# A change to a kernel

A Trainium2 kernel in raw Bass. Each change is traced through the code before it is run; then its result is given, and at the end why.

## The inputs

From the reference program:

~~~python
D_MODEL = 1024
BATCH = 1
SEQ = 256
DEPTH = 1
DEC_BATCH = 1
DEC_SEQ = 1024
PAST_LEN = 512
GRID_W = 64
MLA_HEADS = 8
MLA_NOPE = 64
MLA_ROPE = 32
MLA_V = 64
Q_LORA = 768
KV_LORA = 256
ROPE_BASE = 10000.0
Q_BLOCK = 128
HG_HEADS = 4
HG_DK = 128
HG_DV = 128
HG_CHUNK = 32
N_EXPERTS = 16
EC_FACTOR = 2
D_EXPERT = 1024
ALPHA = (2 * DEPTH) ** 0.25
BETA = (8 * DEPTH) ** -0.25
EPS = 1e-6
IN_WIDTHS = (Q_LORA, KV_LORA, MLA_ROPE, HG_HEADS * HG_DK, HG_HEADS * HG_DK, HG_HEADS * HG_DK,
             HG_HEADS * HG_DV, HG_HEADS * HG_DV, D_MODEL, D_MODEL)
IN_W = sum(IN_WIDTHS)
kernel_name = 'hybrid_mla_hgrn2_ec_flow_step'
~~~

The reference program's inputs, by name, type and shape:

~~~text
x_prompt: float32 [1, 256, 1024]
x_sample: float32 [1, 1024, 1024]
c: float32 [1, 1024]
cache_ckv: float32 [1, 1, 512, 256]
cache_kpe: float32 [1, 1, 512, 32]
state_hgrn: float32 [1, 1, 2, 4, 128, 128]
c_ctx: float32 [1024]
w_ada: float32 [1, 1024, 6144]
b_ada: float32 [1, 6144]
w_in: float32 [1, 1024, 5664]
mla_q_norm: float32 [1, 768]
mla_w_uq: float32 [1, 768, 768]
mla_kv_norm: float32 [1, 256]
mla_w_ukv: float32 [1, 256, 1024]
mla_w_o: float32 [1, 512, 1024]
hgrn_gamma: float32 [2, 2, 512]
hgrn_norm: float32 [1, 128]
hgrn_w_o: float32 [1, 512, 1024]
w_out: float32 [1, 1024, 1024]
ln1_g: float32 [1, 1024]
ln1_b: float32 [1, 1024]
moe_w_router: float32 [1, 1024, 16]
moe_w1: float32 [1, 16, 1024, 1024]
moe_w3: float32 [1, 16, 1024, 1024]
moe_w2: float32 [1, 16, 1024, 1024]
ln2_g: float32 [1, 1024]
ln2_b: float32 [1, 1024]
~~~

## The kernel

This version passes the check below. Parts that the changes do not touch are left out, as marked.

~~~python
import concourse.bass as bass
from concourse import mybir
from contextlib import ExitStack
P = 128
D = 1024
DK = D // P
LAT, CTX, PAST = 1024, 256, 512
TOK = LAT + CTX
KEYS = LAT + PAST + CTX
BLK = TOK // P
LBLK, PBLK = LAT // P, PAST // P
HEADS, NOPE, ROPE, VD = 8, 64, 32, 64
QKD = NOPE + ROPE
QL, KVL = 768, 256
QT_, KT_ = QL // P, KVL // P
HG, CHUNK = 4, 32
HLINKS = 2 * 4 + 2 * 20 + 2
CPB = P // CHUNK
EXPERTS = 16
CAPL, CAPC = 2 * LAT // EXPERTS, 2 * CTX // EXPERTS
CAP = CAPL + CAPC
ALPHA = 2.0 ** 0.25
EPS = 1e-6
SCALE = float(QKD) ** -0.5
GRID_W = 64
UNIT = 256
O_CQ, O_CKV, O_KPE = 0, QL, QL + KVL
O_HQ = O_KPE + ROPE
O_HF, O_HB, O_HI, O_HG = (O_HQ + n * HG * P for n in range(1, 5))
O_GA = O_HG + HG * P
O_GB = O_GA + D
TCH = [(0, 512), (512, 512), (1024, 256)]
VROWS = 89
R_BADA, R_C, R_QN, R_KVN, R_HN, R_GAM = 0, 48, 64, 70, 72, 73
class Chain:
    def __init__(self, eng, sem):
        self.eng, self.sem, self.n, self.reg, self.per = eng, sem, 0, None, 0
    def link(self, ins):
        ins.then_inc(self.sem, 1)
        self.n += 1
        self.eng.wait_ge(self.sem, self.n if self.reg is None else self.reg * self.per + self.n)
    def enter(self, reg, per, first=0):
        self.n -= first * per
        self.reg, self.per, self.at = reg, per, self.n
    def leave(self, times):
        assert self.n - self.at == self.per, (self.n - self.at, self.per)
        self.n, self.reg = self.at + times * self.per, None
def flow_step(nc, x_prompt, x_sample, c, cache_ckv, cache_kpe, state_hgrn, c_ctx, w_ada, b_ada, w_in,
# ... lines 49 to 52 left out
    ALU, ACT, AX = mybir.AluOpType, mybir.ActivationFunctionType, mybir.AxisListType
    ctx = ExitStack()
    with ctx:
        def sem(name):
            return ctx.enter_context(nc.semaphore(name))
        WORDS = 53184
        arena = ctx.enter_context(nc.sbuf_tensor("arena", [P, WORDS], F32))
        ps = ctx.enter_context(nc.psum_tensor("ps", [P, 8, 512], F32))
        mod_rows = nc.dram_tensor("mod_rows", [96, P], F32, kind="Internal").ap()
        h2_rows = nc.dram_tensor("h2_rows", [TOK, D], F32, kind="Internal").ap()
        acc_rows = nc.dram_tensor("acc_rows", [TOK, D], F32, kind="Internal").ap()
        def at(off, *dims):
            size = 1
            for d in dims:
                size *= d
            assert off + size <= WORDS, (off, dims)
            v = arena[:, off:off + size]
            if len(dims) == 2:
                v = v.rearrange("p (a b) -> p a b", b=dims[1])
            if len(dims) == 3:
                v = v.rearrange("p (a b c) -> p a b c", b=dims[1], c=dims[2])
            return v
        K0 = 50000
        ident, ones = at(K0, P), at(K0 + 128, P)
        masks = at(K0 + 256, 2, P)
        modv = at(K0 + 512, 2, 48)
        vcol = at(K0 + 608, VROWS + 7)
        scond = at(K0 + 704, DK, 2)
        lb, oml, noml = at(K0 + 720, 2, HG), at(K0 + 728, 2, HG), at(K0 + 736, 2, HG)
        eps = at(K0 + 744, 1)
# ... lines 83 to 85 left out
        hT = at(0, DK, TOK)
# ... lines 87 to 108 left out
        hw = [at(20480 + 1024 * s, DK, P) for s in range(5)]
        hq, hgate = at(25600, TOK), at(26880, TOK)
        kd, bd, ed, ke = ([at(28160 + 5120 * d + 1280 * n, TOK) for d in range(2)] for n in range(4))
        vh, vx = at(38400, BLK, P), at(39680, BLK, CPB, P)
        sring = [at(44800 + P * n, P) for n in range(16)]
        am = [at(o, P) for o in (46848, 46976, 49280, 49408)]
        ket = [at(47104 + P * n, P) for n in range(2)]
        st0, fin = at(47360, 2, P), at(47616, 2, P)
        reset = at(47872, TOK)
        dec = at(49152, 2, TOK // CHUNK)
        oh = at(10240, HG * TOK)
        gw = [at(20480 + 3072 * s, 24, P) for s in range(2)]
        mt = at(26624, DK * TOK)
        wout = at(36864, DK, D)
        gate_a = [at(45056 + 1024 * s, 512) for s in range(2)]
        gate_b = [at(45568 + 1024 * s, 512) for s in range(2)]
        g1b, scb, shb = ([at(2048 * n + 1024 * g, D) for g in range(2)] for n in range(3))
# ... lines 126 to 129 left out
        RQ = 80
# ... lines 131 to 133 left out
        HALFL = LAT // 2
# ... lines 135 to 177 left out
        hp_mm, hp_act, ln_rd, cs_rd, e_rd, hg_rd, vx_rd = (sem(n) for n in (
            "head_proj_matmuls", "head_proj_by_act", "logf_ready", "cumsum_ready", "exp_ready",
            "decayed_ready", "vx_ready"))
        kt_mm, a_mm, u_mm, oo_mm = sem("kend_transposed"), sem("a_matmuls"), sem("u_matmuls"), sem("o_matmuls")
        ket_rd, am_rd, st_rd, u_free, of_ev, ob_ev = (sem(n) for n in (
            "ket_ready", "am_ready", "states_ready", "u_read", "o_fwd_evacuated", "o_bwd_added"))
        sq_rd, hss_mm, hs_read, tail_rd = sem("head_squares"), sem("head_ssq"), sem("head_ssq_read"), sem("head_done")
        gw_in, GW0 = au_in[0:2], 16 * HEADS
        x_in, XIN0, HW0 = xin_in[0:2], 16, 16
        def tokens_in_sem(b):
            return xin_in[b] if b < 5 else hw_in[b - 5]
        def rows_in(b):
            if b < 5:
                return xin_in[b], XIN0 + (16 * (BLK // 2) if b < 2 else 0)
            return hw_in[b - 5], HW0 + 16 * HG
# ... lines 193 to 210 left out
        block = ctx.enter_context(nc.Block())
        def chunk(t, n):
            return t[:, TCH[n][0]:TCH[n][0] + TCH[n][1]]
        W_IN = w_in[0].rearrange("(k p) n -> p k n", p=P)
        W_ADA = w_ada[0].rearrange("(k p) n -> p k n", p=P)
        W_UQ = w_uq[0].rearrange("(k p) n -> p k n", p=P)
        W_UKV = w_ukv[0].rearrange("(k p) n -> p k n", p=P)
        HCOLS = (O_HI, O_HF, O_HB, O_HG, O_HQ)
        W_OM = w_o_mla[0].rearrange("(k p) n -> p k n", p=P)
        W_OH = w_o_hg[0].rearrange("(k p) n -> p k n", p=P)
        NPR = 27
        FIRST = [*range(QT_, QT_ + KT_), None, *range(QT_)]
        def squares(pos):
            return 3 * sum(o is not None for o in FIRST[:pos])
        def pr_free(eng, i):
            j = i - 5
            if j < 0:
                return
            if j >= NPR:
                eng.wait_ge(ex_dve, j - NPR + 1)
            elif FIRST[j // 3] is None:
                eng.wait_ge(pr_dve, j + 1)
            else:
                eng.wait_ge(pr_act, squares(j // 3) + j % 3 + 1)
        QB = BLK
        ORDER = [*range(LBLK, BLK), *range(LBLK)]
        NCH = [1 if j >= LBLK else 3 for j in ORDER]
        M0 = [sum(NCH[:r]) for r in range(QB + 1)]
        CPH = M0[QB]
        HALF = CPH // 2
        def steps(d):
            return list(range(BLK)) if d == 0 else [*range(LBLK - 1, -1, -1), *range(BLK - 1, LBLK - 1, -1)]
        SEQ = [(d, b) for d in range(2) for b in steps(d)]
        NS = len(SEQ)
        def after_loop_wait(eng):
            eng.sem_inc(passed, 1)
        @block.sync
        def _(sp):
# ... lines 249 to 260 left out
            def token_rows(b, lat, con):
                return lat[0, b * P:(b + 1) * P, :] if b < LBLK else con[0, (b - LBLK) * P:(b - LBLK + 1) * P, :]
# ... lines 263 to 277 left out
            def head_weights(h):
                sp.dma_start(wuq[:, :, 0:QKD], W_UQ[:, :, bass.ds(h * QKD, QKD)]).then_inc(wq_in, 16)
            def pair_weights(i):
                for s in range(2):
                    sp.dma_start(wukk[:, :, s * NOPE:(s + 1) * NOPE],
                                 W_UKV[:, :, bass.ds((2 * i + s) * (NOPE + VD), NOPE)]).then_inc(wv_in, 16)
                    sp.dma_start(wukv[:, :, s * VD:(s + 1) * VD],
                                 W_UKV[:, :, bass.ds((2 * i + s) * (NOPE + VD) + NOPE, VD)]).then_inc(wv_in, 16)
            def ada_weights(h):
                for a in range(4):
                    sp.dma_start(aslot[a], W_ADA[:, :, bass.ds((16 + 4 * h + a) * P, P)]).then_inc(au_in[a], 16)
                sp.dma_start(brow[0:1, :], b_ada[:, bass.ds((16 + 4 * h) * P, 512)]).then_inc(br_in, 16)
# ... lines 290 to 299 left out
            def ada_rows_out(h):
                sp.wait_ge(au_ev, h + 1)
                for g in range(2):
                    sp.dma_start(mod_rows[bass.ds(g * 48 + 16 + 4 * h, 4), :], arow[g:g + 97:32, :]).then_inc(ar_out, 16)
            def next_head(h):
                ada_rows_out(h)
                sp.wait_ge(au_mm, h + 1)
                ada_weights(h + 1)
                sp.wait_ge(q_mm, h + 1)
                head_weights(h + 1)
# ... lines 310 to 332 left out
            def merge_weights(s, col):
                sp.dma_start(gw[s][:, 0:8, :], W_IN[:, :, bass.ds(O_GA + col, P)]).then_inc(gw_in[s], 16)
                sp.dma_start(gw[s][:, 8:16, :], W_IN[:, :, bass.ds(O_GB + col, P)]).then_inc(gw_in[s], 16)
                sp.dma_start(gw[s][:, 16:20, :], W_OM[:, :, bass.ds(col, P)]).then_inc(gw_in[s], 16)
                sp.dma_start(gw[s][:, 20:24, :], W_OH[:, :, bass.ds(col, P)]).then_inc(gw_in[s], 16)
# ... lines 338 to 346 left out
            def mod_row(g, j):
                return mod_rows[g * 48 + j * 8:g * 48 + j * 8 + 8, :].rearrange("(o a) p -> o (a p)", o=1)\
                    .to_broadcast([P, D])
# ... lines 350 to 362 left out
            W = [w1, w3]
            def up_src(e, u, which):
                return W[which][0, e].rearrange("(k p) n -> p k n", p=P)[:, :, u * UNIT:(u + 1) * UNIT]
# ... lines 366 to 404 left out
        def _(pe):
# ... lines 406 to 432 left out
            def sums(pos):
                o = FIRST[pos]
                for n in range(3):
                    q = squares(pos) + n
                    pe.wait_ge(pr_act, q + 1)
                    if o < QT_:
                        pe.wait_ge(rs_read, 3)
                    pe.matmul(ps[:, 5 + n, 0:TCH[n][1]], ones, sqr[q % 3][:, 0:TCH[n][1]],
                              start=(o in (0, QT_)), stop=(o in (QT_ - 1, QT_ + KT_ - 1))).then_inc(ssq_mm, 1)
# ... lines 442 to 486 left out
            with pe.Fori(0, HEADS // 2) as i:
# ... lines 488 to 505 left out
                for s in range(2):
# ... lines 507 to 527 left out
                    def scores(r, c):
                        m, j = M0[r] + c, ORDER[r]
                        if m == 0:
                            pe.wait_ge(q_rd, 3 * h + 3)
                            pe.wait_ge(qm_rd, 2)
                            pe.wait_ge(k_act, 2 * i + 2)
                            pe.wait_ge(k_dve, i + 1)
                        if m >= 5:
                            pe.wait_ge(p_rd, CPH * h + m - 4)
                        w, lo = (512, c * 512) if j < LBLK else (CTX, LAT + PAST)
                        pe.matmul(ps[:, m % 5, 0:w], qT[:, j * P:(j + 1) * P], kT[s][:, lo:lo + w],
                                  start=True, stop=True).then_inc(s_mm, 1)
                    def turned(r, c):
                        m = M0[r] + c
                        pe.wait_ge(p_rd, CPH * h + m + 1)
                        pe.wait_ge(pt_act if m % 2 else pt_dve, HALF * h + m // 2 + 1)
                        for q in range(4 if NCH[r] == 3 else 2):
                            last = pe.transpose(ps[:, 6 + m % 2, q * P:(q + 1) * P],
                                                prob[r % 2][:, (c * 4 + q) * P:(c * 4 + q + 1) * P], ident)
                        last.then_inc(t_mm, 1)
                    def weighted(r, c):
                        m = M0[r] + c
                        if c == 0:
                            if r == 0:
                                pe.wait_ge(au_ev, h + 1)
                            pe.wait_ge(o_ev, QB * h + r + 1)
                        pe.wait_ge(pt_act if m % 2 else pt_dve, HALF * h + m // 2 + 2)
                        n = 4 if NCH[r] == 3 else 2
                        for q in range(n):
                            vb = 4 * c + q if n == 4 else LBLK + PBLK + q
                            end = c == NCH[r] - 1 and q == n - 1
                            last = pe.matmul(ps[:, 5, 0:P], vhead[s][:, vb, :], probT[r % 2][:, 4 * c + q, :],
                                             start=(c == 0 and q == 0), stop=end)
                        if end:
                            last.then_inc(pv_mm, 1)
# ... lines 563 to 574 left out
                            weighted(r, 1)
                            weighted(r, 2)
                        else:
                            weighted(r, 0)
            pe.wait_ge(o_ev, QB * HEADS + 1)
            pe.sem_inc(oo_mm, 2)
            with pe.Fori(0, HG) as h:
                pe.wait_ge(hw_in[0], HW0 + 16 * h + 16)
                for n in range(3):
                    for b in range(4 * n, min(4 * n + 4, BLK)):
                        for k in range(DK):
                            last = pe.matmul(ps[:, n, (b % 4) * P:(b % 4 + 1) * P], hT[:, k, b * P:(b + 1) * P],
                                             hw[0][:, k, :], start=(k == 0), stop=(k == DK - 1))
                    last.then_inc(hp_mm, 1)
                for m in range(1, 5):
                    pe.wait_ge(hw_in[m], HW0 + 16 * h + 16)
                    for n in range(3):
                        if m == 1:
                            pe.wait_ge(hs_read, 3 * h + 1 + n)
                        else:
                            pe.wait_ge(hp_act, 15 * h + 3 * (m - 2) + n + 1)
                        for k in range(DK):
                            last = pe.matmul(ps[:, 3 * (m % 2) + n, 0:TCH[n][1]], hw[m][:, k, :],
                                             chunk(hT[:, k], n), start=(k == 0), stop=(k == DK - 1))
                        last.then_inc(hp_mm, 1)
                def products(s):
                    d, b = SEQ[s]
                    blk = slice(b * P, (b + 1) * P)
                    pe.wait_ge(ket_rd, NS * h + s + 1)
                    pe.transpose(ps[:, 6 + s % 2, 0:P], ke[d][:, blk], ident).then_inc(kt_mm, 1)
                    pe.wait_ge(am_rd, NS * h + s + 1)
                    pe.matmul(ps[:, 1 + s % 2, 0:P], kd[d][:, blk], ed[d][:, blk],
                              start=True, stop=True).then_inc(a_mm, 1)
                def update(s):
                    b = SEQ[s][1]
                    pe.wait_ge(ket_rd, NS * h + s + 3)
                    pe.wait_ge(u_free, NS * h + s + 1)
                    pe.matmul(ps[:, 3 + s % 2, :], ket[s % 2], vx[:, b].rearrange("p c v -> p (c v)"),
                              start=True, stop=True).then_inc(u_mm, 1)
                pe.wait_ge(hp_act, 15 * h + 15)
                pe.wait_ge(hg_rd, 2 * h + 1)
                pe.wait_ge(vx_rd, 4 * h + 4)
# ... lines 617 to 619 left out
                for s in range(NS):
# ... lines 621 to 625 left out
                    if s + 1 < NS:
                        update(s + 1)
                    pe.wait_ge(am_rd, NS * h + s + 3)
                    pe.wait_ge(st_rd, NS * h + s + 1)
                    if 2 <= s < BLK + 2:
                        pe.wait_ge(of_ev, BLK * h + s - 1)
                    elif s >= BLK + 2:
                        pe.wait_ge(ob_ev, BLK * h + s - BLK - 1)
                    ob = 0 if s % 2 else 5
                    pe.matmul(ps[:, ob, 0:P], vh[:, b, :], am[s % 4], start=True, stop=False)
                    for p in range(CPB):
                        cc = p if d == 0 else CPB - 1 - p
                        last = pe.matmul(ps[:, ob, cc * CHUNK:(cc + 1) * CHUNK], sring[(4 * s + p) % 16],
                                         ed[d][:, b * P + cc * CHUNK:b * P + (cc + 1) * CHUNK],
                                         start=False, stop=(p == CPB - 1))
                    last.then_inc(oo_mm, 1)
                pe.wait_ge(sq_rd, h + 1)
                for n in range(3):
                    pe.matmul(ps[:, (6, 7, 5)[n], 0:TCH[n][1]], ones, chunk(bd[0], n),
                              start=True, stop=True).then_inc(hss_mm, 1)
            pe.wait_ge(hs_read, 3 * HG + 3)
            with pe.Fori(0, DK // 2) as i:
                for s in range(2):
                    pe.wait_ge(gw_in[s], GW0 + 64 * i + 64)
                    for n in range(3):
                        u = 3 * s + n
                        bank = 4 * (u % 2)
# ... lines 653 to 655 left out
                            for k in range(DK):
                                pe.matmul(ps[:, bank + q, 0:w], gw[s][:, 8 * q + k, :], chunk(hT[:, k], n),
                                          start=(k == 0), stop=(k == DK - 1))
                        for k in range(HG):
                            pe.matmul(ps[:, bank + 2, 0:w], gw[s][:, 16 + k, :], om[:, k * TOK + TCH[n][0]:k * TOK + TCH[n][0] + w],
                                      start=(k == 0), stop=(k == HG - 1))
                        pe.wait_ge(tail_rd, HG + 1)
                        for k in range(HG):
                            last = pe.matmul(ps[:, bank + 3, 0:w], gw[s][:, 20 + k, :],
                                             oh[:, k * TOK + TCH[n][0]:k * TOK + TCH[n][0] + w],
                                             start=(k == 0), stop=(k == HG - 1))
                        last.then_inc(mg_mm, 1)
            mtk = mt.rearrange("p (k t) -> p k t", t=TOK)
            pe.wait_ge(mg_ev, 26)
            pe.wait_ge(wout_in, 16)
            def h2_transposed(b):
                pe.wait_ge(h2_rd, b + 1)
                if b >= 1:
                    pe.wait_ge(ht_ev, b)
                for k in range(DK):
                    last = pe.transpose(ps[:, 4 + k // 4, (k % 4) * P:(k % 4 + 1) * P],
                                        h2[b % 2][:, k * P:(k + 1) * P], ident)
                last.then_inc(ht_mm, 1)
            def logits(b):
                pe.wait_ge(ht_ev, b + 1)
                if b >= 1:
                    pe.wait_ge(lexp_rd, b)
                else:
                    pe.wait_ge(bc_in, 16 * 9)
                for k in range(DK):
                    last = pe.matmul(ps[:, 6, 0:EXPERTS], h2T[b % 2][:, k, :], wrt[:, k, :],
                                     start=(k == 0), stop=(k == DK - 1))
                last.then_inc(lg_mm, 1)
            def affinities(b):
                pe.wait_ge(af_rd, b + 1)
                if b >= 1:
                    pe.wait_ge(af_ev, b)
                pe.transpose(ps[0:RQ, 7, 0:P], affp[b % 2], ident).then_inc(af_mm, 1)
            for b in range(BLK + 3):
                if b < BLK:
# ... lines 696 to 710 left out
            pe.wait_ge(af_ev, BLK)
            pe.transpose(ps[:, 0, 0:RQ], topv[0:RQ, :], ident[0:RQ, 0:RQ]).then_inc(top_mm, 1)
            pe.transpose(ps[:, 1, 0:RQ], topf[0:RQ, :], ident[0:RQ, 0:RQ]).then_inc(top_mm, 1)
            pe.wait_ge(g2_in, 32)
            pe.transpose(ps[:, 2, 0:16], g2row[0:16, :], ident[0:16, 0:16]).then_inc(top_mm, 1)
            def tokens_transposed(e):
                pe.wait_ge(xg_in, 32 * e + 32)
                for k in range(DK):
                    bank, c = 4 + k // 3, (k % 3) * CAP
                    pe.transpose(ps[:, bank, c:c + CAPL], xl[:, k * P:(k + 1) * P], ident)
                    last = pe.transpose(ps[:, bank, c + CAPL:c + CAP], xc[0:CAPC, k * P:(k + 1) * P],
                                        ident[0:CAPC, 0:CAPC])
                    if k % 3 == 2 or k == DK - 1:
                        last.then_inc(xe_mm, 1)
# ... lines 725 to 743 left out
                def back(d):
                    if d % 2:
                        pe.wait_ge(yt_dve, 4 * e + d // 2 + 2)
                    else:
                        pe.wait_ge(yt_act, 4 * e + d // 2 + 2)
                    c = (d % 4) * P
                    pe.transpose(ps[:, 4 + d // 4, c:c + P], yt[:, d, 0:CAPL], ident)
                    last = pe.transpose(ps[0:CAPC, 6 + d // 4, c:c + P], yt[:, d, CAPL:CAP], ident)
                    if d % 4 == 3:
                        last.then_inc(yb_mm, 1)
# ... lines 754 to 773 left out
        def _(dve):
# ... lines 775 to 873 left out
                    def chunk_max(r, c):
                        m = M0[r] + c
                        dve.wait_ge(s_mm, CPH * h + m + 1)
                        w = 512 if NCH[r] == 3 else CTX
                        o = 8 * (r % 2) + (c if NCH[r] == 3 else 3)
                        ins = dve.reduce_max(att[:, o:o + 1], ps[:, m % 5, 0:w], AX.X)
                        if c == NCH[r] - 1:
                            ch.link(ins)
                    def neg_max(r):
                        o = 8 * (r % 2)
                        if NCH[r] == 3:
                            ch.link(dve.reduce_max(att[:, o + 3:o + 4], att[:, o:o + 3], AX.X))
                        dve.tensor_scalar_mul(att[:, o + 4:o + 5], att[:, o + 3:o + 4], -SCALE).then_inc(nb_rd, 1)
                    def turned_out(r, c):
                        m = M0[r] + c
                        if c < NCH[r] and m % 2 == 0:
                            dve.wait_ge(t_mm, CPH * h + m + 1)
                            w = 4 if NCH[r] == 3 else 2
                            dve.tensor_copy(probT[r % 2][:, 4 * c:4 * c + w, :].rearrange("p a b -> p (a b)"),
                                            ps[:, 6, 0:w * P]).then_inc(pt_dve, 1)
# ... lines 894 to 909 left out
                        ch.link(dve.reciprocal(rin[vo:vo + VD, :], ps[so:so + VD, 5, 0:P]))
                        dve.tensor_tensor(om[vo:vo + VD, bass.ds(i * TOK + ORDER[r] * P, P)],
                                          ps[vo:vo + VD, 5, 0:P], rin[vo:vo + VD, :], ALU.mult).then_inc(o_ev, 1)
            ch.leave(HEADS // 2)
            dve.sem_inc(am_rd, 2)
            dve.sem_inc(u_free, 2)
            dve.sem_inc(tail_rd, 1)
            with dve.Fori(0, HG) as h:
                ch.enter(h, HLINKS)
                for d in range(2):
                    step = slice(None) if d == 0 else slice(None, None, -1)
                    dve.wait_ge(ln_rd, 2 * h + d + 1)
                    if d == 0:
                        dve.wait_ge(vx_rd, 4 * h + 4)
                    dve.tensor_tensor_scan(bd[d][:, step], reset, bd[d][:, step], 0.0,
                                           op0=ALU.mult, op1=ALU.add).then_inc(cs_rd, 1)
                    ch.link(dve.tensor_scalar(kd[d], kd[d], noml[:, d, bass.ds(h, 1)], oml[:, d, bass.ds(h, 1)],
                                              ALU.mult, ALU.add))
# ... lines 928 to 931 left out
                    ch.link(dve.tensor_tensor(
                        ke[d].rearrange("p (c t) -> p c t", t=CHUNK), kd[d].rearrange("p (c t) -> p c t", t=CHUNK),
                        dec[:, d, :].rearrange("p (c a) -> p c a", a=1).to_broadcast([P, TOK // CHUNK, CHUNK]),
                        ALU.mult))
                dve.wait_ge(hp_act, 15 * h + 15)
                for d in range(2):
                    dve.tensor_tensor(ed[d], ed[d], hq, ALU.mult).then_inc(hg_rd, 1)
                def scores_masked(s):
                    dve.wait_ge(a_mm, NS * h + s + 1)
                    if s >= 2:
                        dve.wait_ge(oo_mm, NS * h + s - 1)
                    dve.tensor_tensor(am[s % 4], ps[:, 1 + s % 2, 0:P], masks[:, SEQ[s][0], :],
                                      ALU.mult).then_inc(am_rd, 1)
                def add_backward(s):
                    b = SEQ[s][1]
                    dve.wait_ge(oo_mm, NS * h + s + 3)
                    dst = oh[:, bass.ds(h * TOK + b * P, P)]
                    dve.tensor_tensor(dst, ps[:, 0 if s % 2 else 5, 0:P], dst, ALU.add).then_inc(ob_ev, 1)
                scores_masked(0)
                dve.wait_ge(st_in, 16 * h + 16)
                for s in range(NS):
                    d, b = SEQ[s]
                    if s % BLK == 0:
                        dve.tensor_copy(sring[4 * s % 16], st0[:, d, :]).then_inc(s_init, 1)
                        dve.wait_ge(s_init, 2 * h + d + 1)
                    if s + 1 < NS:
                        scores_masked(s + 1)
                    dve.wait_ge(u_mm, NS * h + s + 1)
                    if s % BLK == BLK - 1:
                        dve.wait_ge(fin_out, 16 * h + 16)
                    for p in range(CPB):
# ... lines 963 to 973 left out
                        if p == CPB - 2:
                            ins.then_inc(st_rd, 1)
                            dve.wait_ge(st_rd, NS * h + s + 1)
                        elif p == CPB - 1:
                            ins.then_inc(u_free, 1)
                            dve.wait_ge(u_free, NS * h + s + 3)
                        else:
                            ch.link(ins)
                    if s % BLK == BLK - 1:
                        dve.sem_inc(fin_rd, 1)
                    if s == BLK:
                        dve.wait_ge(of_ev, BLK * h + BLK)
                    if s > BLK:
                        add_backward(s - 1)
                add_backward(NS - 1)
                dve.wait_ge(hs_read, 3 * h + 6)
                dst = oh[:, bass.ds(h * TOK, TOK)]
                dve.wait_ge(ob_ev, BLK * h + BLK)
                ch.link(dve.reciprocal(bd[1], bd[1]))
                ch.link(dve.tensor_tensor(dst, dst, bd[1], ALU.mult))
                dve.scalar_tensor_tensor(dst, dst, vcol[:, R_HN:R_HN + 1], hgate, op0=ALU.mult,
                                         op1=ALU.mult).then_inc(tail_rd, 1)
            ch.leave(HG)
            dve.wait_ge(tail_rd, HG + 1)
            dve.sem_inc(mg_ev, 2)
            with dve.Fori(0, DK // 2) as i:
                ch.enter(i, 12)
                for s in range(2):
                    for n in range(3):
                        u = 3 * s + n
# ... lines 1004 to 1008 left out
                        dve.tensor_tensor(mt[:, bass.ds((2 * i + s) * TOK + TCH[n][0], w)], ga, gb,
                                          ALU.add).then_inc(mg_ev, 1)
            ch.leave(DK // 2)
            dve.wait_ge(bc_in, 16 * 9)
            dve.wait_ge(pads, 4)
            def aff_row(b):
                return 32 * (b // (LBLK // 2))
            def softmax(b):
                dve.wait_ge(lg_mm, b + 1)
                ch.link(dve.reduce_max(st5[:, 40:41], ps[:, 6, 0:EXPERTS], AX.X))
                dve.tensor_scalar_mul(st5[:, 41:42], st5[:, 40:41], -1.0).then_inc(lmax_rd, 1)
                dve.wait_ge(lexp_rd, b + 1)
                ch.link(dve.reciprocal(st5[:, 43:44], st5[:, 42:43]))
                c = aff_row(b)
                if b >= 2:
                    dve.wait_ge(af_mm, b - 1)
                dve.tensor_scalar(affp[b % 2][:, c:c + EXPERTS], ex5, st5[:, 43:44], None,
                                  ALU.mult).then_inc(af_rd, 1)
            def rows_out(b):
                dve.wait_ge(af_mm, b + 1)
                r, c = aff_row(b), b % (LBLK // 2) * P
                dve.tensor_copy(aff[r:r + EXPERTS, c:c + P], ps[r:r + EXPERTS, 7, 0:P]).then_inc(af_ev, 1)
            for b in range(BLK + 3):
                if b < BLK:
# ... lines 1033 to 1038 left out
                    dve.wait_ge(x_in[q], XIN0 + 16 * (b // 2 + 1))
                    dve.scalar_tensor_tensor(z, xt[q], ALPHA, z, op0=ALU.mult, op1=ALU.add).then_inc(z_sum, 1)
                    dve.wait_ge(z_sum, b + 1)
                    for n in range(2):
# ... lines 1043 to 1086 left out
            def take_index(e):
                ch.link(dve.tensor_copy(idx_g[:, 0:1].bitcast(U32), rowi[:, bass.ds(e, 1)].bitcast(U32)))
                dve.tensor_copy(idx_g[0:CAPC, 1:2].bitcast(U32),
                                rowi[0:CAPC, bass.ds(e + 32, 1)].bitcast(U32)).then_inc(ix_rd, 1)
# ... lines 1091 to 1127 left out
            def stats(b):
                o = 18 * b
                dve.wait_ge(rows_in(b)[0], rows_in(b)[1] + 16)
                for n in range(2):
                    ch.link(dve.bn_stats(st8[:, o + 6 * n:o + 6 * n + 6], rows8[b][:, n * 512:(n + 1) * 512]))
                dve.bn_aggr(st8[:, o + 12:o + 14], st8[:, o:o + 12]).then_inc(var_rd, 1)
            def scales(b):
                o = 18 * b
                dve.wait_ge(sd_rd, BLK + b + 1)
                ch.link(dve.reciprocal(st8[:, o + 15:o + 16], st8[:, o + 14:o + 15]))
                dve.scalar_tensor_tensor(st8[:, o + 16:o + 17], st8[:, o + 12:o + 13], -1.0,
                                         st8[:, o + 15:o + 16], op0=ALU.mult, op1=ALU.mult).then_inc(nm_rd, 1)
# ... lines 1140 to 1148 left out
        def _(act):
# ... lines 1150 to 1166 left out
            def root_mean(dst, first, size):
                for n in range(3):
                    act.wait_ge(ssq_mm, first + n)
                    act.activation(chunk(dst, n), ps[:, 5 + n, 0:TCH[n][1]], ACT.Sqrt, bias=eps,
                                   scale=1.0 / size).then_inc(rs_read, 1)
            for pos, o in enumerate(FIRST):
                if o is None:
                    root_mean(rsk, 3 * KT_ - 2, KVL)
                    continue
                for n in range(3):
# ... lines 1177 to 1180 left out
                    act.activation(sqr[q % 3][:, 0:TCH[n][1]], ps[:, (3 * pos + n) % 5, 0:TCH[n][1]],
                                   ACT.Square).then_inc(pr_act, 1)
            root_mean(qm, 3 * (QT_ + KT_) - 2, QL)
            act.wait_ge(qm_rd, 1)
            act.activation(kT[1][NOPE:P, :], kT[0][NOPE:P, :], ACT.Copy).then_inc(qm_rd, 1)
            act.sem_inc(pt_act, 1)
            act.wait_ge(vo_rd, 2)
            with act.Fori(0, HEADS // 2) as i:
# ... lines 1189 to 1202 left out
                for s in range(2):
# ... lines 1204 to 1209 left out
                    def probs(r):
                        o = 8 * (r % 2)
                        act.wait_ge(nb_rd, QB * h + r + 1)
                        for c in range(NCH[r]):
                            w = 512 if NCH[r] == 3 else CTX
                            act.activation(prob[r % 2][:, c * 512:c * 512 + w], ps[:, (M0[r] + c) % 5, 0:w],
                                           ACT.Exp, bias=att[:, o + 4:o + 5], scale=SCALE).then_inc(p_rd, 1)
                    probs(0)
                    for r in range(QB):
                        for c in range(NCH[r]):
                            m = M0[r] + c
                            if m % 2:
                                act.wait_ge(t_mm, CPH * h + m + 1)
                                w = 4 if NCH[r] == 3 else 2
                                act.activation(probT[r % 2][:, 4 * c:4 * c + w, :].rearrange("p a b -> p (a b)"),
                                               ps[:, 7, 0:w * P], ACT.Copy).then_inc(pt_act, 1)
                        if r + 1 < QB:
                            probs(r + 1)
            act.sem_inc(ket_rd, 2)
            act.sem_inc(hs_read, 3)
            with act.Fori(0, HG) as h:
                def proj(m, dst, func):
                    for n in range(3):
                        act.wait_ge(hp_mm, 15 * h + 3 * m + n + 1)
                        act.activation(chunk(dst, n), ps[:, 3 * (m % 2) + n, 0:TCH[n][1]], func).then_inc(hp_act, 1)
                def decays(d):
                    act.wait_ge(cs_rd, 2 * h + d + 1)
                    act.activation(ed[d], bd[d], ACT.Exp).then_inc(e_rd, 1)
                    act.activation(bd[d], bd[d], ACT.Exp, scale=-1.0).then_inc(e_rd, 1)
                def log_f(d):
                    act.wait_ge(hp_act, 15 * h + 6 + 3 * d)
                    act.activation(bd[d], kd[d], ACT.Ln, bias=lb[:, d, bass.ds(h, 1)],
                                   scale=oml[:, d, bass.ds(h, 1)]).then_inc(ln_rd, 1)
                proj(0, vh.rearrange("p b v -> p (b v)"), ACT.Copy)
                act.wait_ge(tail_rd, h + 1)
                proj(1, kd[0], ACT.Sigmoid)
                log_f(0)
                decays(0)
                proj(2, kd[1], ACT.Sigmoid)
                log_f(1)
                decays(1)
                proj(3, hgate, ACT.Silu)
                proj(4, hq, ACT.Silu)
                def keys_out(s):
                    act.wait_ge(kt_mm, NS * h + s + 1)
                    if s >= 2:
                        act.wait_ge(u_mm, NS * h + s - 1)
                    act.activation(ket[s % 2], ps[:, 6 + s % 2, 0:P], ACT.Copy).then_inc(ket_rd, 1)
                def out_forward(s):
                    act.wait_ge(oo_mm, NS * h + s + 3)
                    act.activation(oh[:, bass.ds(h * TOK + SEQ[s][1] * P, P)], ps[:, 0 if s % 2 else 5, 0:P],
                                   ACT.Copy).then_inc(of_ev, 1)
                keys_out(0)
                for s in range(NS):
                    if s + 1 < NS:
                        keys_out(s + 1)
                    if 1 <= s <= BLK:
                        out_forward(s - 1)
                act.wait_ge(ob_ev, BLK * h + BLK)
                after_loop_wait(act)
                act.activation(bd[0], oh[:, bass.ds(h * TOK, TOK)], ACT.Square).then_inc(sq_rd, 1)
                for n in range(3):
                    act.wait_ge(hss_mm, 3 * h + n + 1)
                    act.activation(chunk(bd[1], n), ps[:, (6, 7, 5)[n], 0:TCH[n][1]], ACT.Sqrt, bias=eps,
                                   scale=1.0 / P).then_inc(hs_read, 1)
            with act.Fori(0, DK // 2) as i:
                for u in range(6):
                    w, bank = TCH[u % 3][1], 4 * (u % 2)
                    act.wait_ge(mg_mm, 6 * i + u + 1)
                    act.activation(gate_a[u % 2][:, 0:w], ps[:, bank, 0:w], ACT.Sigmoid).then_inc(mg_sig, 1)
                    act.activation(gate_b[u % 2][:, 0:w], ps[:, bank + 1, 0:w], ACT.Sigmoid).then_inc(mg_sig, 1)
            for b in range(BLK + 3):
                if b < BLK:
                    q = b % 2
                    act.wait_ge(var_rd, b + 1)
                    act.activation(st5[:, 14:15], st5[:, 13:14], ACT.Sqrt, bias=eps).then_inc(sd_rd, 1)
                    act.wait_ge(nm_rd, b + 1)
                    if b >= 2:
                        act.wait_ge(hs_rd, b - 1)
                        act.wait_ge(xa_rd, b - 1)
                    act.activation(zn[q], zt[q], ACT.Identity, bias=st5[:, 16:17],
                                   scale=st5[:, 15:16]).then_inc(zn_rd, 1)
                if 1 <= b <= BLK:
                    act.wait_ge(ht_mm, b)
                    act.activation(h2T[(b - 1) % 2].rearrange("p a b -> p (a b)"),
                                   ps[:, 4:6, :].rearrange("p a b -> p (a b)"), ACT.Copy).then_inc(ht_ev, 1)
                if 2 <= b <= BLK + 1:
                    act.wait_ge(lmax_rd, b - 1)
# ... lines 1298 to 1301 left out
            def tokens_in(e):
                for n in range(3):
                    act.wait_ge(xe_mm, 3 * e + n + 1)
                    w = 3 if n < 2 else 2
                    act.activation(xeT[:, 3 * n:3 * n + w, :].rearrange("p a b -> p (a b)"),
                                   ps[:, 4 + n, 0:w * CAP], ACT.Copy).then_inc(xe_ev, 1)
            def expert(e, more):
                for f in range(DK):
                    act.wait_ge(up_mm, 8 * e + f + 1)
# ... lines 1311 to 1314 left out
                for d in range(0, DK, 2):
# ... lines 1316 to 1318 left out
                    act.activation(yt[:, d, CAPL:CAP], ps[:, d % 4, CAPL:CAP], ACT.Copy,
                                   scale=modv[:, 1, 40 + d:41 + d]).then_inc(yt_act, 1)
                for half in range(2):
                    act.wait_ge(yb_mm, 2 * e + half + 1)
                    act.activation(yc[0:CAPC, half * 512:(half + 1) * 512], ps[0:CAPC, 6 + half, :], ACT.Copy,
                                   scale=gate_s[0:CAPC, 1:2]).then_inc(yc_rd, 1)
            act.sem_inc(yt_act, 1)
            act.sem_inc(yc_rd, 1)
# ... lines 1327 to 1385 left out
            def gather(e):
                pool.wait_ge(ix_rd, e + 1)
                after_loop_wait(pool)
                pool.indirect_dma_start(xl, None, h2_rows, bass.IndirectOffsetOnAxis(
                    ap=idx_g[:, 0:1].bitcast(U32), axis=0)).then_inc(xg_in, 16)
                pool.indirect_dma_start(xc[0:CAPC, :], None, h2_rows, bass.IndirectOffsetOnAxis(
                    ap=idx_g[0:CAPC, 1:2].bitcast(U32), axis=0)).then_inc(xg_in, 16)
            def scatter(e):
                pool.wait_ge(gs_rd, e + 1)
                pool.wait_ge(yl_rd, 2 * e + 3)
                after_loop_wait(pool)
                pool.indirect_dma_start(acc_rows, bass.IndirectOffsetOnAxis(
                    ap=idx_s[:, 0:1].bitcast(U32), axis=0), yl, None, compute_op=ALU.add).then_inc(sc_out, 16)
                pool.wait_ge(yc_rd, 2 * e + 3)
                after_loop_wait(pool)
                pool.indirect_dma_start(acc_rows, bass.IndirectOffsetOnAxis(
                    ap=idx_s[0:CAPC, 1:2].bitcast(U32), axis=0), yc[0:CAPC, :], None,
                    compute_op=ALU.add).then_inc(sc_out, 16)
# ... lines 1404 to 1426 left out
_INS = ['x_prompt', 'x_sample', 'c', 'cache_ckv', 'cache_kpe', 'state_hgrn', 'c_ctx', 'w_ada', 'b_ada', 'w_in',
        'mla_q_norm', 'mla_w_uq', 'mla_kv_norm', 'mla_w_ukv', 'mla_w_o', 'hgrn_gamma', 'hgrn_norm', 'hgrn_w_o',
        'w_out', 'ln1_g', 'ln1_b', 'moe_w_router', 'moe_w1', 'moe_w3', 'moe_w2', 'ln2_g', 'ln2_b']
_OUTS = [(1, CTX, D), (1, LAT, D), (1, 1, CTX, KVL), (1, 1, CTX, ROPE), (1, 1, 2, HG, P, P)]
def kernel(**inputs):
# ... lines 1432 to 1438 left out
    for name, a in [(n, inputs[n]) for n in _INS] + [("tables", tables), ("rope", rope)]:
        a = _np.ascontiguousarray(a)
        arrays[f"in_{name}_dram"] = a
        args.append(nc.dram_tensor(f"in_{name}_dram", a.shape, _mybir.dt.from_np(a.dtype), kind="ExternalInput").ap())
    for i, shape in enumerate(_OUTS):
        args.append(nc.dram_tensor(f"out_{i}_dram", shape, _mybir.dt.float32, kind="ExternalOutput").ap())
# ... lines 1445 to 1448 left out
~~~

## The check

Each version is built for the chip and then run in the instruction-level simulator with its race detector on. The run must end, and the outputs must be finite and agree with the reference within bounds. A version can fail by a data race, a semaphore race, a deadlock, NaN or inf, wrong values, a read of memory that it has not written, or a refusal by the build. The simulator fills memory that was never written with NaN and refuses most reads of bytes that still belong to an earlier tile. The race detector takes semaphore waits and drains, with what follows from them, as order. Queue order serves between TensorE's matmuls and transposes, except in the row-tile case below; on another engine it does not order a compute instruction's write after an earlier compute instruction's read, whatever the distance. It also counts as data races, when nothing orders them, two engines on one PSUM bank and 32-partition quadrant, reads included; two matmuls from different row tiles of one tiling mode into one bank and quadrant; and two Pool instructions in which different Q7 cores both read or both write the same 16 partitions, the cores being counted from each operand's start partition. A wait on an engine's compute instruction covers its earlier compute instructions. Most reads of SBUF or PSUM bytes last written under another tensor's name are refused, padding included.

## Change 1, to the kernel above

~~~diff
--- before.py
+++ after.py
@@ -14,7 +14,7 @@
 QL, KVL = 768, 256
 QT_, KT_ = QL // P, KVL // P
 HG, CHUNK = 4, 32
-HLINKS = 2 * 4 + 2 * 20 + 2
+HLINKS = 2 * 4 + 2 * 20 + 1
 CPB = P // CHUNK
 EXPERTS = 16
 CAPL, CAPC = 2 * LAT // EXPERTS, 2 * CTX // EXPERTS
@@ -116,6 +116,8 @@
         st0, fin = at(47360, 2, P), at(47616, 2, P)
         reset = at(47872, TOK)
         dec = at(49152, 2, TOK // CHUNK)
+        ot, osq = at(30720, BLK, P), at(35840, BLK, P)
+        oss, orm, orr = (at(49232 + 12 * n, BLK) for n in range(3))
         oh = at(10240, HG * TOK)
         gw = [at(20480 + 3072 * s, 24, P) for s in range(2)]
         mt = at(26624, DK * TOK)
@@ -181,7 +183,7 @@
         kt_mm, a_mm, u_mm, oo_mm = sem("kend_transposed"), sem("a_matmuls"), sem("u_matmuls"), sem("o_matmuls")
         ket_rd, am_rd, st_rd, u_free, of_ev, ob_ev = (sem(n) for n in (
             "ket_ready", "am_ready", "states_ready", "u_read", "o_fwd_evacuated", "o_bwd_added"))
-        sq_rd, hss_mm, hs_read, tail_rd = sem("head_squares"), sem("head_ssq"), sem("head_ssq_read"), sem("head_done")
+        sq_rd, rms_rd, ot_mm, oh_rd = sem("head_normed"), sem("head_rms"), sem("head_transposed"), sem("head_out")
         gw_in, GW0 = au_in[0:2], 16 * HEADS
         x_in, XIN0, HW0 = xin_in[0:2], 16, 16
         def tokens_in_sem(b):
@@ -578,19 +580,24 @@
                             weighted(r, 0)
             pe.wait_ge(o_ev, QB * HEADS + 1)
             pe.sem_inc(oo_mm, 2)
-            with pe.Fori(0, HG) as h:
+            def values(h):
                 pe.wait_ge(hw_in[0], HW0 + 16 * h + 16)
                 for n in range(3):
+                    if n == 2 and not isinstance(h, int):
+                        pe.wait_ge(ob_ev, BLK * h)
                     for b in range(4 * n, min(4 * n + 4, BLK)):
                         for k in range(DK):
-                            last = pe.matmul(ps[:, n, (b % 4) * P:(b % 4 + 1) * P], hT[:, k, b * P:(b + 1) * P],
-                                             hw[0][:, k, :], start=(k == 0), stop=(k == DK - 1))
+                            last = pe.matmul(ps[:, (1, 2, 0)[n], (b % 4) * P:(b % 4 + 1) * P],
+                                             hT[:, k, b * P:(b + 1) * P], hw[0][:, k, :],
+                                             start=(k == 0), stop=(k == DK - 1))
                     last.then_inc(hp_mm, 1)
+            def head(h, more):
                 for m in range(1, 5):
                     pe.wait_ge(hw_in[m], HW0 + 16 * h + 16)
                     for n in range(3):
                         if m == 1:
-                            pe.wait_ge(hs_read, 3 * h + 1 + n)
+                            if n == 2:
+                                pe.wait_ge(oh_rd, 3 * h + 3)
                         else:
                             pe.wait_ge(hp_act, 15 * h + 3 * (m - 2) + n + 1)
                         for k in range(DK):
@@ -632,18 +639,25 @@
                     elif s >= BLK + 2:
                         pe.wait_ge(ob_ev, BLK * h + s - BLK - 1)
                     ob = 0 if s % 2 else 5
-                    pe.matmul(ps[:, ob, 0:P], vh[:, b, :], am[s % 4], start=True, stop=False)
+                    pe.matmul(ps[:, ob, 0:P], am[s % 4], vh[:, b, :], start=True, stop=False)
                     for p in range(CPB):
                         cc = p if d == 0 else CPB - 1 - p
-                        last = pe.matmul(ps[:, ob, cc * CHUNK:(cc + 1) * CHUNK], sring[(4 * s + p) % 16],
+                        last = pe.matmul(ps[cc * CHUNK:(cc + 1) * CHUNK, ob, 0:P],
                                          ed[d][:, b * P + cc * CHUNK:b * P + (cc + 1) * CHUNK],
-                                         start=False, stop=(p == CPB - 1))
+                                         sring[(4 * s + p) % 16], start=False, stop=True)
                     last.then_inc(oo_mm, 1)
+                if more:
+                    values(h + 1)
                 pe.wait_ge(sq_rd, h + 1)
                 for n in range(3):
-                    pe.matmul(ps[:, (6, 7, 5)[n], 0:TCH[n][1]], ones, chunk(bd[0], n),
-                              start=True, stop=True).then_inc(hss_mm, 1)
-            pe.wait_ge(hs_read, 3 * HG + 3)
+                    for b in range(4 * n, min(4 * n + 4, BLK)):
+                        last = pe.transpose(ps[:, (6, 7, 5)[n], (b % 4) * P:(b % 4 + 1) * P], ot[:, b, :], ident)
+                    last.then_inc(ot_mm, 1)
+            values(0)
+            with pe.Fori(0, HG - 1) as h:
+                head(h, True)
+            head(HG - 1, False)
+            pe.wait_ge(ob_ev, BLK * HG)
             with pe.Fori(0, DK // 2) as i:
                 for s in range(2):
                     pe.wait_ge(gw_in[s], GW0 + 64 * i + 64)
@@ -659,7 +673,7 @@
                         for k in range(HG):
                             pe.matmul(ps[:, bank + 2, 0:w], gw[s][:, 16 + k, :], om[:, k * TOK + TCH[n][0]:k * TOK + TCH[n][0] + w],
                                       start=(k == 0), stop=(k == HG - 1))
-                        pe.wait_ge(tail_rd, HG + 1)
+                        pe.wait_ge(oh_rd, 3 * HG + 3)
                         for k in range(HG):
                             last = pe.matmul(ps[:, bank + 3, 0:w], gw[s][:, 20 + k, :],
                                              oh[:, k * TOK + TCH[n][0]:k * TOK + TCH[n][0] + w],
@@ -913,7 +927,7 @@
             ch.leave(HEADS // 2)
             dve.sem_inc(am_rd, 2)
             dve.sem_inc(u_free, 2)
-            dve.sem_inc(tail_rd, 1)
+            dve.sem_inc(oh_rd, 3)
             with dve.Fori(0, HG) as h:
                 ch.enter(h, HLINKS)
                 for d in range(2):
@@ -945,8 +959,7 @@
                 def add_backward(s):
                     b = SEQ[s][1]
                     dve.wait_ge(oo_mm, NS * h + s + 3)
-                    dst = oh[:, bass.ds(h * TOK + b * P, P)]
-                    dve.tensor_tensor(dst, ps[:, 0 if s % 2 else 5, 0:P], dst, ALU.add).then_inc(ob_ev, 1)
+                    dve.tensor_tensor(ot[:, b, :], ps[:, 0 if s % 2 else 5, 0:P], ot[:, b, :], ALU.add).then_inc(ob_ev, 1)
                 scores_masked(0)
                 dve.wait_ge(st_in, 16 * h + 16)
                 for s in range(NS):
@@ -986,15 +999,17 @@
                     if s > BLK:
                         add_backward(s - 1)
                 add_backward(NS - 1)
-                dve.wait_ge(hs_read, 3 * h + 6)
-                dst = oh[:, bass.ds(h * TOK, TOK)]
-                dve.wait_ge(ob_ev, BLK * h + BLK)
-                ch.link(dve.reciprocal(bd[1], bd[1]))
-                ch.link(dve.tensor_tensor(dst, dst, bd[1], ALU.mult))
-                dve.scalar_tensor_tensor(dst, dst, vcol[:, R_HN:R_HN + 1], hgate, op0=ALU.mult,
-                                         op1=ALU.mult).then_inc(tail_rd, 1)
+                dve.wait_ge(rms_rd, h + 1)
+                ch.link(dve.reciprocal(orr, orm))
+                dve.tensor_tensor(ot, ot, orr.rearrange("p (b a) -> p b a", a=1).to_broadcast([P, BLK, P]),
+                                  ALU.mult).then_inc(sq_rd, 1)
+                for n in range(3):
+                    dve.wait_ge(ot_mm, 3 * h + n + 1)
+                    dve.scalar_tensor_tensor(oh[:, bass.ds(h * TOK + TCH[n][0], TCH[n][1])],
+                                             ps[:, (6, 7, 5)[n], 0:TCH[n][1]], vcol[:, R_HN:R_HN + 1],
+                                             chunk(hgate, n), op0=ALU.mult, op1=ALU.mult).then_inc(oh_rd, 1)
             ch.leave(HG)
-            dve.wait_ge(tail_rd, HG + 1)
+            dve.wait_ge(oh_rd, 3 * HG + 3)
             dve.sem_inc(mg_ev, 2)
             with dve.Fori(0, DK // 2) as i:
                 ch.enter(i, 12)
@@ -1226,12 +1241,13 @@
                         if r + 1 < QB:
                             probs(r + 1)
             act.sem_inc(ket_rd, 2)
-            act.sem_inc(hs_read, 3)
             with act.Fori(0, HG) as h:
+                ch.enter(h, 1)
                 def proj(m, dst, func):
+                    banks = (1, 2, 0) if m == 0 else range(3 * (m % 2), 3 * (m % 2) + 3)
                     for n in range(3):
                         act.wait_ge(hp_mm, 15 * h + 3 * m + n + 1)
-                        act.activation(chunk(dst, n), ps[:, 3 * (m % 2) + n, 0:TCH[n][1]], func).then_inc(hp_act, 1)
+                        act.activation(chunk(dst, n), ps[:, banks[n], 0:TCH[n][1]], func).then_inc(hp_act, 1)
                 def decays(d):
                     act.wait_ge(cs_rd, 2 * h + d + 1)
                     act.activation(ed[d], bd[d], ACT.Exp).then_inc(e_rd, 1)
@@ -1241,13 +1257,13 @@
                     act.activation(bd[d], kd[d], ACT.Ln, bias=lb[:, d, bass.ds(h, 1)],
                                    scale=oml[:, d, bass.ds(h, 1)]).then_inc(ln_rd, 1)
                 proj(0, vh.rearrange("p b v -> p (b v)"), ACT.Copy)
-                act.wait_ge(tail_rd, h + 1)
                 proj(1, kd[0], ACT.Sigmoid)
                 log_f(0)
                 decays(0)
                 proj(2, kd[1], ACT.Sigmoid)
                 log_f(1)
                 decays(1)
+                act.wait_ge(oh_rd, 3 * h + 3)
                 proj(3, hgate, ACT.Silu)
                 proj(4, hq, ACT.Silu)
                 def keys_out(s):
@@ -1257,21 +1273,22 @@
                     act.activation(ket[s % 2], ps[:, 6 + s % 2, 0:P], ACT.Copy).then_inc(ket_rd, 1)
                 def out_forward(s):
                     act.wait_ge(oo_mm, NS * h + s + 3)
-                    act.activation(oh[:, bass.ds(h * TOK + SEQ[s][1] * P, P)], ps[:, 0 if s % 2 else 5, 0:P],
-                                   ACT.Copy).then_inc(of_ev, 1)
+                    act.activation(ot[:, SEQ[s][1], :], ps[:, 0 if s % 2 else 5, 0:P], ACT.Copy).then_inc(of_ev, 1)
+                def squares_summed(s):
+                    b = SEQ[s][1]
+                    act.wait_ge(ob_ev, BLK * h + s - BLK + 1)
+                    return act.activation(osq[:, b, :], ot[:, b, :], ACT.Square, accum_out=oss[:, b:b + 1])
                 keys_out(0)
                 for s in range(NS):
                     if s + 1 < NS:
                         keys_out(s + 1)
                     if 1 <= s <= BLK:
                         out_forward(s - 1)
-                act.wait_ge(ob_ev, BLK * h + BLK)
-                after_loop_wait(act)
-                act.activation(bd[0], oh[:, bass.ds(h * TOK, TOK)], ACT.Square).then_inc(sq_rd, 1)
-                for n in range(3):
-                    act.wait_ge(hss_mm, 3 * h + n + 1)
-                    act.activation(chunk(bd[1], n), ps[:, (6, 7, 5)[n], 0:TCH[n][1]], ACT.Sqrt, bias=eps,
-                                   scale=1.0 / P).then_inc(hs_read, 1)
+                    if s > BLK:
+                        squares_summed(s - 1)
+                ch.link(squares_summed(NS - 1))
+                act.activation(orm, oss, ACT.Sqrt, bias=eps, scale=1.0 / P).then_inc(rms_rd, 1)
+            ch.leave(HG)
             with act.Fori(0, DK // 2) as i:
                 for u in range(6):
                     w, bank = TCH[u % 3][1], 4 * (u % 2)
~~~

### Trace

1. The diff in order.
- `HLINKS`: 50 to 49.
- New views: `ot` (30720), `osq` (35840), and `oss, orm, orr` at 49232, 49244, 49256.
- Semaphores: `rms_rd, ot_mm, oh_rd` replace `hss_mm, hs_read, tail_rd`.
- PE: projection 0 moves into `values(h)`, banks (1, 2, 0). The rest is `head(h, more)`, where m == 1 waits on `oh_rd` for n == 2 only.
- PE: output matmuls have swapped operands; state terms go to 32-partition slices of bank 5 or 0.
- PE: `values(h + 1)` runs before the tail. The tail transposes `ot` into 6, 7, 5. The loop is peeled, and the merge waits change.
- DVE: preload `oh_rd` by 3; `add_backward` into `ot`; tail of reciprocal, scale and three fused writes to `oh`.
- ACT: chain of one link, `proj` banks (1, 2, 0) for m == 0, `oh_rd` wait before `hgate`, `out_forward` into `ot`, `squares_summed`, one Sqrt.

2. Chains. DVE formerly had two links in the tail (`reciprocal`, `tensor_tensor`) and now has one, so 8 + 40 + 1 = 49 satisfies the assertion in `leave`. ACT has `ch.enter(h, 1)` and one `ch.link(squares_summed(NS - 1))`. The definition of `ch` on ACT would lie in lines left out, so nothing rests on it.

3. Views. `kd, bd, ed, ke` start at 28160 + 5120d + 1280n, so `ed[0]` is 30720 and `ed[1]` is 35840. Thus `ot` is `ed[0]` and `osq` is `ed[1]`, inside the same arena tensor. Does `out_forward(s)` overwrite a block still needed? It waits `oo_mm` at NS*h+s+3, so PE has finished block b in both `products(s)` and the output matmuls. `squares_summed(s)` waits `ob_ev` at BLK*h+s-BLK+1, and `add_backward(s)` had waited for that step's `oo_mm`; `ed[1]` block b is finished. `dec` ends at 49152+80 = 49232, where `oss` begins; `orr` ends at 49266, below `am` at 49280. No overlap there.

4. Next head's reuse of `ed[0]`. ACT `decays(0)` waits `cs_rd`, issued by DVE after its `ot_mm` wait at 3h+3, so the transposes of `ot` are over. Closed.

5. Output matmul. `am` is [source, target], from `kd` as stationary operand and `ed` as moving. `am.T @ vh` gives [target, value]. A state term uses 32 columns of `ed` and yields 32 targets on partitions 32cc..32cc+31. The first matmul with `start=True` covers 128 partitions and sets the bits in all four quadrants of columns 0..127; the Trainium skill's PSUM page states that a later matmul without `first_mm` accumulates where the bit is set. Each quadrant gets one such addition. Slices at 0, 32, 64 and 96 are legal column tiles, and all share row start 0. Correct.

6. Counts. `hp_mm`: `values(0)` gives 3, `head(0)` 12 more, then `values(1)` reaches 18 = 15*1+3. ACT wants 15h+3m+n+1, which matches. `oh_rd`: preload 3, after head h 3h+6; PE and ACT in head h+1 want 3(h+1)+3 = 3h+6, and the merge wants 3*4+3 = 15. These agree.

7. Banks when `values(h + 1)` starts. Banks 1 and 2 held the masked-score products; at s = 19 PE waited `am_rd` NS*h+22, which includes the preload of 2, so both were read. Bank 0 held output 19; `pe.wait_ge(ob_ev, BLK * h)` with argument h+1 asks for 10h+10, so DVE has read it. For `values(0)` the `o_ev` wait closes the attention banks. Entry into these banks is sound.

8. Banks 3, 4 and 5 at m == 1. Banks 3 and 4 held updates, read by DVE before `sq_rd`, for which PE waited in the previous tail. Bank 5 held the last transposes, guarded at n == 2 by `oh_rd` 3h+3. Closed.

9. Exit from banks 1, 2, 0. In head 0, ACT runs `proj(0, vh...)` with `banks = (1, 2, 0)`:
- n = 0 reads bank 1, raises `hp_act` to 1;
- n = 1 reads bank 2, raises it to 2;
- n = 2 reads bank 0, raises it to 3.
PE at m = 2 still writes `ps[:, 3 * (m % 2) + n, ...]`, thus banks 0, 1, 2, after `pe.wait_ge(hp_act, 15 * h + 3 * (m - 2) + n + 1)`, thus 1, 2, 3. For n = 1, value 2 covers the read of bank 1; for n = 2, value 3 covers bank 2. For n = 0, value 1 says only that bank 1 has been read, while PE writes bank 0, whose read gives value 3.

10. Can another wait close it? Before m = 2 PE passes m = 1: `hw_in[1]` and `oh_rd` at 3. In head 0 that `oh_rd` comes from the DVE preload `dve.sem_inc(oh_rd, 3)` and says nothing of ACT's reads. `hw_in[2]` announces a weight load into a slot PE has not yet used in this loop; the issuing lines are left out, but a load of head 0's weights has no cause to follow ACT's bank 0 read. In a middle head, h = 2, the same pair appears: PE waits 31 and ACT's read of bank 0 gives 33. At h = 3 they are 46 and 48. Formerly `proj(0)` read 0, 1, 2 in order, so the same expression matched; the permutation broke it. ACT order does not help, since value 1 precedes the later read.

11. Remaining places. m = 3 writes 3, 4, 5 against `proj(1)` reading 3, 4, 5 in order; m = 4 matches `proj(2)`. In the DVE tail `ot_mm` 3h+n+1 matches three increments over banks 6, 7, 5. ACT writes `hgate` after `oh_rd` 3h+3, so the former tail has read it. The `wout` load covers 36864 up, touching `osq` blocks 8 and 9 (36864..37120), which ACT now writes after the last `oo_mm`; the waits before that load are left out, so this stays open.

12. Weighing. No circular wait appears: `values(h + 1)` depends on backward adds that need only earlier PE work. The fault of step 9 is in every head from the first: PE's m = 2, n = 0 matmuls write bank 0 with no order after ACT's Copy out of bank 0, same partitions. It is a PSUM data race, and it may also put the wrong numbers in `vh` blocks 8 and 9. The detector should report the race first.

Verdict before the run: it fails with a data race (chance of passing: 4 in 100).

### Result

The version failed with a data race.

~~~text
PsumBankConflict: PSUM bank conflict (core 0): PE WRITE(ps) and the earlier Activation READ(ps) both use PSUM bank 0, partitions 0-31, and nothing orders them: the earlier instruction is Activation instruction #469 and engine PE is only synchronized with Activation instructions through #467.
Prior Instruction I-7332 : ACT Activation wait:S[head_proj_matmuls]>=R[Activation_tmp_7329] out=[dt.float32@arena_set+39424:[[53184, 128], [1, 256]]] in=[dt.float32@ps_set:[[4096, 128], [1, 256]], 0, 1, 0] func=ActivationFunctionType.Copy  update:S[head_proj_by_act]++1
Current Instruction I-2349 :  PE Matmult wait:S[head_proj_by_act]>=R[PE_tmp_2346] out=[dt.float32@ps_set:[[4096, 128], [1, 512]]] in=[dt.float32@arena_set:[[53184, 128], [1, 512]], dt.float32@arena_set+22528:[[53184, 128], [1, 128]]] start_tensor_calc=True stop_tensor_calc=False tile_size=(128, 128) tile_position=(0, 0) 
~~~

## Trying a fix

Step 9 found this fault, and step 10 found no other wait that closes it. The current instruction I-2349 writes bank 0 with weights at 22528, which is `hw[2]`, so m = 2, n = 0. The prior Activation #469 is the 256-wide Copy from bank 0; PE is ordered only through #467.

~~~diff
--- before.py
+++ after.py
@@ -600,5 +600,5 @@
                                 pe.wait_ge(oh_rd, 3 * h + 3)
                         else:
-                            pe.wait_ge(hp_act, 15 * h + 3 * (m - 2) + n + 1)
+                            pe.wait_ge(hp_act, 15 * h + (3 if m == 2 else 3 * (m - 2) + n + 1))
                         for k in range(DK):
                             last = pe.matmul(ps[:, 3 * (m % 2) + n, 0:TCH[n][1]], hw[m][:, k, :],
~~~

All three m = 2 writes now wait for 15h + 3, the last Copy of `proj(0)`. That Copy needs only matmuls of `values`, already issued, so no circular wait arises. No count or address changes, and m = 3 and m = 4 keep their matching order. The main risk is the open point of step 11: the `wout` load may meet `osq` blocks 8 and 9, since its waits are not printed. A pass is more likely than not. Chance of passing: 72 in 100.

The patched version passed the check.

The pass confirms that the wait closes the conflict and that nothing else fails the check; the patched version was not run on a chip. It cures the fault. Only the first m = 2 write needs the higher count, and the later two follow it in queue order. What it gives up is starting m = 2 after the first copy; writing the banks of m = 2 and of m = 4 as 1, 2, 0, with ACT's reads to match, could keep that, but it was not tried. With m = 2 alone permuted, the waits of m = 4 would have the same fault.

## Why change 1 failed

A running count releases a bank only if the writer has waited for at least the value that the bank's read raises. In the starting kernel `proj(0)` read banks 0, 1, 2, so `15 * h + 3 * (m - 2) + n + 1` matched.

The check supplies the conflict rule. The Trainium skill's PSUM page says that a TensorE write and a ScalarE read in one bank and quadrant together raise a hardware error and spoil the read. A chip has no order here either; whether they would meet there is not run.

The trace in hindsight. The verdict before the run was right. Step 9 decided it, and step 10 ruled out `oh_rd` as a closing wait; its counts for h = 2 and h = 3 hold. Step 11 is wrong on one point: `squares_summed` writes `osq` block 9 for s = 18, so that write follows only the `oo_mm` of step 18; only block 8, for s = 19, is written after the last one. Step 2, for ACT's `ch`, step 10, for `hw_in[2]`, and step 11, for the `wout` load, rest on left-out lines. The failing run settles the `hw_in[2]` doubt, since no wait on it ordered PE after the read. The patched version keeps `osq` where it was and passes, so the check found no race between the `wout` load and blocks 8 and 9.

To carry over. When a change permutes the PSUM banks that one stage fills and empties, recount the waits of the next stage that writes those banks. Waits that start at the first read's count and rise by one per write fit only while both stages take the banks in the same order; otherwise, where no other wait covers the read, the wait before a write, or an earlier one of the same engine, has to ask for at least the count that the bank's read raises.
